# A change to a kernel

A Trainium2 kernel in Tile for eight cores. Each change is traced through the code before it is run; then its result is given, and at the end why.

## The inputs

From the reference program:

~~~python
D_MODEL = 1024
BATCH = 1
SEQ = 2048
DEPTH = 1
MIX_WIDTH = D_MODEL
GLA_HEADS = 4
GLA_DK = 64
GLA_DV = 128
GLA_QK = GLA_HEADS * GLA_DK
GLA_V = GLA_HEADS * GLA_DV
GLA_GATE_RANK = 16
GLA_GATE_NORM = 16.0
HGRN_HEADS = 4
HGRN_DF = 128
HGRN_DV = 128
HGRN_F = HGRN_HEADS * HGRN_DF
HGRN_V = HGRN_HEADS * HGRN_DV
D_FF = 4 * D_MODEL
CHUNK = 64
EPS = 1e-6
IN_SPLITS = (GLA_QK, GLA_QK, GLA_V, GLA_V, GLA_GATE_RANK, HGRN_F, HGRN_F, HGRN_V, HGRN_V)
IN_COLS = sum(IN_SPLITS)
kernel_name = "hybrid_gla_hgrn2_sandwich_block"
_drawn_inputs = setup_float32
def setup_float32(seed: int = 0) -> dict:
    key = jax.random.key(0)
    ks = jax.random.split(key, 16)
    f32 = jnp.float32
    def nrm(k, shape, fan_in):
        return jax.random.normal(k, shape, f32) * (fan_in ** -0.5)
    def gain(k, shape):
        return 1.0 + 0.02 * jax.random.normal(k, shape, f32)
    return {
        "x": jax.random.normal(ks[0], (BATCH, SEQ, D_MODEL), f32),
        "w_in": nrm(ks[1], (DEPTH, D_MODEL, IN_COLS), D_MODEL),
        "w_gk_up": nrm(ks[2], (DEPTH, GLA_GATE_RANK, GLA_QK), GLA_GATE_RANK),
        "b_gk": 0.02 * jax.random.normal(ks[3], (DEPTH, GLA_QK), f32),
        "gla_norm_w": gain(ks[4], (DEPTH, GLA_V)),
        "hgrn_norm_w": gain(ks[5], (DEPTH, HGRN_V)),
        "hgrn_lower_bounds": 0.01 * jax.random.normal(ks[6], (DEPTH + 1, HGRN_F), f32),
        "w_out": nrm(ks[7], (DEPTH, MIX_WIDTH, D_MODEL), MIX_WIDTH),
        "pre_mix_norm": gain(ks[8], (DEPTH, D_MODEL)),
        "post_mix_norm": gain(ks[9], (DEPTH, D_MODEL)),
        "pre_mlp_norm": gain(ks[10], (DEPTH, D_MODEL)),
        "post_mlp_norm": gain(ks[11], (DEPTH, D_MODEL)),
        "w_up": nrm(ks[12], (DEPTH, D_MODEL, D_FF), D_MODEL),
        "w_down": nrm(ks[13], (DEPTH, D_FF, D_MODEL), D_FF),
    }
def setup_float32(seed=0):
    import zlib
    import numpy as np
    out = dict(_drawn_inputs(seed))
    spreads = {}
    factors = {'b_gk': 8.0,
     'gla_norm_w': 74.749,
     'hgrn_norm_w': 70.787,
     'hgrn_lower_bounds': 56.634,
     'post_mix_norm': 10.173,
     'pre_mlp_norm': 41.018,
     'post_mlp_norm': 58.079}
    for name, (base, spread) in spreads.items():
        noise = np.random.default_rng([zlib.crc32(name.encode()), seed]).standard_normal(out[name].shape)
        drawn = base * np.exp(spread * noise) if base else spread * noise
        out[name] = __import__('jax').numpy.asarray(drawn.astype(out[name].dtype))
    for name, factor in factors.items():
        out[name] = (out[name] * factor).astype(out[name].dtype)
    return out
def setup_inputs():
    return {k: jnp.asarray(v).astype(jnp.bfloat16) for k, v in setup_float32(0).items()}
~~~

## The kernel

This version passes the check below. Parts that the changes do not touch are left out, as marked.

~~~python
import contextlib
import numpy as np
import concourse.bass as bass
from concourse import mybir
from concourse.replica_groups import get_cc_xor_peer_info
BF = mybir.dt.bfloat16
F32 = mybir.dt.float32
U16 = mybir.dt.uint16
AF = mybir.ActivationFunctionType
OP = mybir.AluOpType
EPS = 1e-6
GROUPS = [list(range(8))]
GMIN = -10.0
FMIN = float(np.exp(GMIN))
def input_shard_spec():
    return {"x": (None, ("core_a", "core_b", "hbm"), None)}
def kernel(tc, ins, outs):
    nc = tc.nc
    out = outs[0]
    w_in, w_out, w_up, w_dn = ins["w_in"][0], ins["w_out"][0], ins["w_up"][0], ins["w_down"][0]
    act, dve, pe, pool, sp = nc.scalar, nc.vector, nc.tensor, nc.gpsimd, nc.sync
    ENG = mybir.EngineType
# ... lines 23 to 34 left out
    with contextlib.ExitStack() as stack, tc.sbuf_pool(name="sb", bufs=1) as sb, tc.sbuf_pool(name="wp", bufs=8) as wp, \
            tc.sbuf_pool(name="tmp", bufs=2) as tp, tc.psum_pool(name="ps", bufs=4) as ps, \
            tc.manual_schedule(engines={ENG.PE, ENG.Activation, ENG.DVE, ENG.Pool, ENG.SP}):
        vra = sb.tile([8, 128], BF, name="vra")
        vrb = sb.tile([8, 128], BF, name="vrb")
        ident = sb.tile([128, 128], BF, name="ident")
        act.dma_start(out=ident[:], in_=ident_d[:, :])
        act.dma_start(out=vra[:], in_=ins["pre_mix_norm"][0].rearrange("(k p) -> k p", p=128))
        act.preload_act_table_set("natural_log_exp_and_others")
        exbl = sb.tile([128, 8, 12], BF, name="exbl")
        exall = sb.tile([128, 8, 768], BF, name="exall", tag="S1")
        cc = stack.enter_context(tc.collective(replica_groups=GROUPS, shared_outs=[exbl[:], exall[:]], sems=2))
        xt = [sb.tile([128, 1024], BF, name=f"xt{a}", tag=f"xt{a}") for a in range(2)]
        xv = ins["x"][0].rearrange("(a p) d -> a p d", p=128)
        sp.dma_start(out=xt[0][:], in_=xv[0])
        sp.dma_start(out=xt[1][:], in_=xv[1])
        pool.dma_start(out=vrb[:], in_=ins["hgrn_lower_bounds"].rearrange("l (k p) -> (l k) p", p=128))
        vr = sb.tile([18, 128], BF, name="vr")
        r0 = 0
        for nm, n in (("b_gk", 2), ("pre_mlp_norm", 8), ("gla_norm_w", 4), ("hgrn_norm_w", 4)):
            pool.dma_start(out=vr[r0:r0 + n, :], in_=ins[nm][0].rearrange("(k p) -> k p", p=128))
            r0 += n
        wtiles = {}
        def after(dma, dep):
            tc.add_manual_dep(dma.ins, dep.ins.name, mybir.DependencyInfo(mybir.DependencyClass.Sync, mybir.DependencyReason.DATA),
                              reason="keeps the DMA queues short ahead of an exchange")
        def wload(name, c0, n, splits=1, dep=None):
            t = wp.tile([128, 8, 512], BF, name="w", tag="w")
            st = n // splits
            for s in range(splits):
                d = sp.dma_start(out=t[:, :, s * st:(s + 1) * st],
                                 in_=w_in[:, c0 + s * st:c0 + (s + 1) * st].rearrange("(k p) c -> p k c", p=128))
                if dep is not None and s == 0:
                    after(d, dep)
            wtiles[name] = t
        wload("hf", 2064, 512, 2)
        wglr = sb.tile([128, 8, 16], BF, name="wglr")
        sp.dma_start(out=wglr[:], in_=w_in[:, 1536:1552].rearrange("(k p) c -> p k c", p=128))
        wgk = sb.tile([16, 256], BF, name="wgk")
        sp.dma_start(out=wgk[:], in_=ins["w_gk_up"][0])
        wload("qk", 0, 512)
        wload("gv", 512, 512)
        wload("hi", 2576, 512)
        pid = sp.partition_id()
        mrank = sb.tile([128, 8], F32, name="mrank")
        sp.dma_start(out=mrank[:], in_=rank_d[bass.ds(pid, 1)].rearrange("o p r -> (o p) r"))
        maskt = sb.tile([128, 128], U16, name="maskt")
        sp.dma_start(out=maskt[:], in_=mask_d[:, :])
        wload("hq", 1552, 512)
        wload("gg", 1024, 512)
        def load_more(dep):
            wo = []
            for i in range(2):
                t = wp.tile([128, 4, 1024], BF, name="w", tag="w")
                d = sp.dma_start(out=t[:], in_=w_out[i * 512:(i + 1) * 512, :].rearrange("(k p) c -> p k c", p=128))
                if i == 0:
                    after(d, dep)
                wo.append(t)
            pmx = sb.tile([128, 1024], BF, name="pmx")
            sp.dma_start(out=pmx[:], in_=ins["post_mix_norm"][0:1, :].to_broadcast([128, 1024]))
            pml = sb.tile([128, 1024], BF, name="pml")
            sp.dma_start(out=pml[:], in_=ins["post_mlp_norm"][0:1, :].to_broadcast([128, 1024]))
            xp1 = sb.tile([128, 1024], BF, name="xp1", tag="xt1")
            pmx1 = sb.tile([128, 512], BF, name="pmx1", tag="rB")
            pml1 = sb.tile([128, 512], BF, name="pml1", tag="zero")
            pair = sb.tile([128, 128], F32, name="pair", tag="rBh")
            sp.dma_start(out=pair[:], in_=pair_d[:, :])
            for h in range(2):
                rows, c = slice(h * 64, h * 64 + 64), slice(h * 512, h * 512 + 512)
                sp.dma_start(out=xp1[rows, :].rearrange("p (s c) -> p s c", s=2),
                             in_=ins["x"][0, 128:256, c].rearrange("(s t) c -> t s c", s=2))
                sp.dma_start(out=pmx1[rows, :], in_=ins["post_mix_norm"][0:1, c].to_broadcast([64, 512]))
                sp.dma_start(out=pml1[rows, :], in_=ins["post_mlp_norm"][0:1, c].to_broadcast([64, 512]))
            wu = []
            for i in range(8):
                t = wp.tile([128, 8, 512], BF, name="w", tag="w")
                sp.dma_start(out=t[:], in_=w_up[:, i * 512:(i + 1) * 512].rearrange("(k p) c -> p k c", p=128))
                wu.append(t)
            wd = []
            for i in range(8):
                t = wp.tile([128, 4, 1024], BF, name="w", tag="w")
                sp.dma_start(out=t[:], in_=w_dn[i * 512:(i + 1) * 512, :].rearrange("(k p) c -> p k c", p=128))
                wd.append(t)
            return wo, pmx, pml, wu, wd, xp1, pmx1, pml1, pair
        epsb = sb.tile([128, 1], F32, name="epsb")
        dve.memset(epsb[:], EPS)
        oneb = sb.tile([128, 1], F32, name="oneb")
        dve.memset(oneb[:], 1.0)
        ones = sb.tile([128, 128], BF, name="ones")
        dve.memset(ones[:], 1.0 / 128.0)
        zero = sb.tile([128, 256], F32, name="zero", tag="zero")
        dve.memset(zero[:], 0.0)
        warm = ps.tile([128, 256], F32, name="warm", tag="o", bufs=2)
        def warmup(n):
            for _ in range(n):
                pe.matmul(warm[:], lhsT=ones[:], rhs=zero[:].bitcast(BF)[:, 0:256], start=True, stop=True)
        warmup(11)
        sc_all = sb.tile([128, 3, 8, 128], BF, name="sc_all")
        for s in (0, 2):
            pool.memset(sc_all[:, s].bitcast(F32), 0.0)
        s0 = sb.tile([128, 8, 128], BF, name="s0")
        pool.memset(s0[:, 0:4, :].bitcast(F32), 0.0)
        ssx = sb.tile([128, 2, 2], F32, name="ssx")
        rx = sb.tile([128, 2], F32, name="rx")
        vT = sb.tile([128, 34], F32, name="vT")
        xrT = sb.tile([128, 8, 256], BF, name="xrT", tag="kdy")
        xnT = sb.tile([128, 8, 256], BF, name="xnT", tag="xnT")
        xps = {}
        def square_x(a):
            jk = tp.tile([128, 1024], BF, name="jk", tag="f2k", bufs=6)
            act.activation(jk[:, 0:512], xt[a][:, 0:512], AF.Square, accum_out=ssx[:, 0, a:a + 1])
            jk = tp.tile([128, 1024], BF, name="jk", tag="f2k", bufs=6)
            dve.scalar_tensor_tensor(out=jk[:, 512:], in0=xt[a][:, 512:], scalar=1.0, in1=xt[a][:, 512:], op0=OP.mult, op1=OP.mult,
                                     accum_out=ssx[:, 1, a:a + 1])
        def xevac_dve(a, k0, k1):
            dve.tensor_tensor(out=xrT[:, k0:k1, a * 128:(a + 1) * 128], in0=xps[a, k0 // 4][:, k0 % 4:k0 % 4 + k1 - k0],
                              in1=vT[:, k0:k1].unsqueeze(2).to_broadcast([128, k1 - k0, 128]), op=OP.mult)
        def xevac_act(a, k0, k1):
            for k in range(k0, k1):
                act.activation(xrT[:, k, a * 128:(a + 1) * 128], xps[a, k // 4][:, k % 4, :], AF.Copy, scale=vT[:, k:k + 1])
        vps = ps.tile([128, 8], BF, name="vps", tag="s", bufs=2)
        vpl = ps.tile([128, 8], BF, name="vpl", tag="s", bufs=2)
        for a in range(2):
            for hh in range(2):
                p = ps.tile([128, 4, 128], BF, name="xp", tag="z")
# ... lines 160 to 179 left out
        sm = sb.tile([128, 8, 4], F32, name="sm")
# ... lines 181 to 185 left out
        for a in range(2):
            dg = tp.tile([128, 128], BF, name="dg", tag="dg")
# ... lines 188 to 190 left out
        def zpair(wt, c0, xnT=xnT):
            p = ps.tile([128, 2, 256], F32, name="zp", tag="z")
            for j in range(2):
                for k in range(8):
                    pe.matmul(p[:, j, :], lhsT=wt[:, k, c0 + j * 128:c0 + (j + 1) * 128], rhs=xnT[:, k, :], start=(k == 0), stop=(k == 7))
            return p
        bT = sb.tile([128, 6, 256], F32, name="bT", tag="bT")
        kT = sb.tile([128, 6, 256], BF, name="kT")
        qT = sb.tile([128, 6, 256], BF, name="qT")
        gT = sb.tile([128, 6, 256], F32, name="gT", tag="xlt")
        sgf = []
        rB = sb.tile([128, 256], F32, name="rB", tag="rB")
        rBh = sb.tile([128, 256], BF, name="rBh", tag="rBh")
        for pr in range(2):
            p = zpair(wtiles["hf"], pr * 256, xrT)
            if pr == 0:
                rps = ps.tile([128, 256], F32, name="rps", tag="s", bufs=2)
                for a in range(2):
                    pe.matmul(rps[:, a * 128:(a + 1) * 128], lhsT=ones[:], rhs=dgx[a][:], start=True, stop=True)
                dve.tensor_scalar(out=rB[:], in0=rps[:], scalar1=128.0, scalar2=None, op0=OP.mult)
                act.activation(rBh[:], rB[:], AF.Copy)
            s = tp.tile([128, 2, 256], F32, name="sgf", tag="f2k", bufs=6)
            dve.tensor_tensor(out=s[:], in0=p[:], in1=rB[:].unsqueeze(1).to_broadcast([128, 2, 256]), op=OP.mult)
            act.activation(s[:], s[:], AF.Sigmoid)
            sgf.append(s)
            if pr == 0:
                for hh in range(2):
                    ks = slice(hh * 4, hh * 4 + 4)
                    dve.tensor_tensor(out=xnT[:, ks, :], in0=xrT[:, ks, :], in1=rBh[:].unsqueeze(1).to_broadcast([128, 4, 256]), op=OP.mult)
        dve.tensor_tensor(out=sm[:, 5, :], in0=sm[:, 3, :], in1=sm[:, 4, :], op=OP.add)
        dve.reciprocal(sm[:, 5, :], sm[:, 5, :])
        lb = sb.tile([128, 3, 4], F32, name="lb")
        dve.tensor_tensor(out=sm[:, 6, :], in0=sm[:, 3, :], in1=sm[:, 5, :], op=OP.mult)
        dve.tensor_scalar(out=lb[:, 0, :], in0=sm[:, 6, :], scalar1=FMIN, scalar2=None, op0=OP.max)
        dve.tensor_scalar(out=lb[:, 1, :], in0=sm[:, 6, :], scalar1=-1.0, scalar2=1.0, op0=OP.mult, op1=OP.add)
        dve.tensor_scalar(out=lb[:, 2, :], in0=sm[:, 6, :], scalar1=1.0, scalar2=-1.0, op0=OP.mult, op1=OP.add)
        for h in range(4):
            pool.tensor_scalar(out=kT[:, 2 + h, :], in0=sgf[h // 2][:, h % 2, :], scalar1=lb[:, 2, h:h + 1], scalar2=lb[:, 1, h:h + 1],
                               op0=OP.mult, op1=OP.add)
        act.preload_act_table_set("natural_log_exp_and_others")
        pg = ps.tile([16, 256], F32, name="pg", tag="s", bufs=2)
        for k in range(8):
            pe.matmul(pg[:], lhsT=wglr[:, k, :], rhs=xnT[:, k, :], start=(k == 0), stop=(k == 7))
        glrT = sb.tile([16, 256], BF, name="glrT")
        dve.tensor_copy(out=glrT[:], in_=pg[:])
        pk = zpair(wtiles["qk"], 256)
        vps2 = ps.tile([128, 18], BF, name="vps2", tag="s", bufs=2)
        pe.transpose(vps2[:], vr[:], ident[0:18, 0:18])
        dve.tensor_copy(out=vT[:, 24:26], in_=vps2[:, 0:2])
        dve.tensor_copy(out=vT[:, 8:24], in_=vps2[:, 2:18])
        pu = ps.tile([128, 2, 256], F32, name="pu", tag="s", bufs=2)
        for j in range(2):
            pe.matmul(pu[:, j, :], lhsT=wgk[:, j * 128:(j + 1) * 128], rhs=glrT[:], start=True, stop=True)
        def scan(t):
            return dve.tensor_tensor_scan(out=bT[:, t, :], data0=gT[:, t, :], data1=zero[:], initial=0.0, op0=OP.add, op1=OP.add)
        ua = sb.tile([128, 2, 256], F32, name="ua", tag="ua")
        um = sb.tile([128, 2, 256], F32, name="um", tag="um")
        b80 = sb.tile([128, 2], F32, name="b80")
        dve.tensor_scalar(out=b80[:], in0=vT[:, 24:26], scalar1=80.0, scalar2=None, op0=OP.add)
        for h in range(4):
            act.activation(gT[:, 2 + h, :], sgf[h // 2][:, h % 2, :], AF.Ln, bias=lb[:, 0, h:h + 1], scale=lb[:, 1, h:h + 1])
            scan(2 + h)
            if h == 0:
                for j in range(2):
                    dve.tensor_scalar(out=ua[:, j, :], in0=pu[:, j, :], scalar1=vT[:, 24 + j:25 + j], scalar2=-80.0, op0=OP.add, op1=OP.max)
        exb = sb.tile([128, 6], F32, name="exb")
        dve.tensor_copy(out=exb[:, 2:6], in_=bT[:, 2:6, 255])
        act.activation(ua[:], ua[:], AF.Exp, scale=-1.0)
        act.activation(ua[:], ua[:], AF.Ln, bias=oneb[:])
        for j in range(2):
            dve.tensor_scalar(out=um[:, j, :], in0=pu[:, j, :], scalar1=b80[:, j:j + 1], scalar2=0.0, op0=OP.add, op1=OP.min)
        dve.tensor_tensor(out=um[:], in0=um[:], in1=ua[:], op=OP.subtract)
        dve.tensor_scalar(out=gT[:, 0:2, :], in0=um[:], scalar1=1.0 / 16.0, scalar2=GMIN, op0=OP.mult, op1=OP.max)
        kd = sb.tile([128, 6, 256], BF, name="kd", tag="kdy")
        def kexp(t):
            act.activation(kd[:, t, :], bT[:, t, :], AF.Exp, bias=exb[:, t:t + 1], scale=-1.0)
        def kmul(t):
            dve.tensor_tensor(out=kd[:, t, :], in0=kd[:, t, :], in1=kT[:, t, :], op=OP.mult)
        act.copy(kT[:, 0:2, :], pk[:])
        pqz = zpair(wtiles["qk"], 0)
        for t in (2, 3, 4, 5):
# ... lines 272 to 279 left out
        exh = sb.tile([128, 12], BF, name="exh")
        dve.tensor_copy(out=exh[:, 0:6], in_=exb[:])
        dve.tensor_tensor(out=exh[:, 6:12], in0=exb[:], in1=exh[:, 0:6], op=OP.subtract)
        vt = sb.tile([128, 2, 1024], BF, name="vt", tag="vt")
        def values(gi, nm, eng, rows=(0, 1)):
            for a in rows:
                p = ps.tile([128, 512], F32, name="vp", tag="z")
                for k in range(8):
                    pe.matmul(p[:], lhsT=xnT[:, k, a * 128:(a + 1) * 128], rhs=wtiles[nm][:, k, :], start=(k == 0), stop=(k == 7))
                if eng is act:
                    act.copy(vt[:, a, gi * 512:(gi + 1) * 512], p[:])
                else:
                    dve.tensor_copy(out=vt[:, a, gi * 512:(gi + 1) * 512], in_=p[:])
        xlt = sb.tile([128, 4, 6, 256], BF, name="xlt", tag="xlt")
        dq = sb.tile([128, 3, 6, 256], BF, name="dq", tag="S0")
        qd, kg, qg = dq[:, 0], dq[:, 1], dq[:, 2]
        LV = (256, 128, 64, 32)
        xl = {l: xlt[:, li] for li, l in enumerate(LV)}
        HG, GL = slice(2, 6), slice(0, 2)
        fl = lambda ap: ap.rearrange("p t i -> p (t i)")
        last_rel = [None]
        def relative(ts, l, eng):
            n = ts.stop - ts.start
            if n == 2:
                d = tp.tile([128, 512], F32, name="relg", tag="f2k", bufs=6)
            else:
                d = tp.tile([128, 1024], F32, name="rel", tag="rel", bufs=3)
            bv = bT[:, ts, :].rearrange("p t (n l) -> p (t n) l", l=l)
            dv = d[:, 0:n * 256].rearrange("p (m l) -> p m l", l=l)
            m = n * 256 // l
            if l == 16:
                eng.tensor_tensor(out=dv, in0=bv, in1=bv[:, :, 7:8].to_broadcast([128, m, l]), op=OP.subtract)
            else:
                hl = l // 2
                ref = bv[:, :, hl - 1:hl].to_broadcast([128, m, hl])
                eng.tensor_tensor(out=dv[:, :, 0:hl], in0=ref, in1=bv[:, :, 0:hl], op=OP.subtract)
                last_rel[0] = eng.tensor_tensor(out=dv[:, :, hl:], in0=bv[:, :, hl:], in1=ref, op=OP.subtract)
            return d[:, 0:n * 256]
        def expo(ts, l, d):
            if l == 16:
                act.activation(fl(kg[:, ts, :]), d, AF.Exp, scale=-1.0)
                act.activation(fl(qd[:, ts, :]), d, AF.Exp)
            else:
                act.activation(fl(xl[l][:, ts, :]), d, AF.Exp)
        def times(ts, l, half):
            src = (kT, qT)[half]
            if l == 16:
                o = (kg, qd)[half]
                dve.tensor_tensor(out=fl(o[:, ts, :]), in0=fl(o[:, ts, :]), in1=fl(src[:, ts, :]), op=OP.mult)
            elif l == 0:
                dve.tensor_tensor(out=fl(qg[:, ts, :]), in0=fl(qg[:, ts, :]), in1=fl(src[:, ts, :]), op=OP.mult)
            else:
                hl = l // 2
                c = slice(half * hl, half * hl + hl)
                xv = xl[l][:, ts, :].rearrange("p t (n l) -> p (t n) l", l=l)[:, :, c]
                sv = src[:, ts, :].rearrange("p t (n l) -> p (t n) l", l=l)[:, :, c]
                dve.tensor_tensor(out=xv, in0=xv, in1=sv, op=OP.mult)
        relh = {l: relative(HG, l, pool) for l in (16, 32, 64)}
        inc0 = cc.remote_dma_broadcast_einops(exbl[:], exh[:], remote_sem=cc.sems[0], repeat="R p f -> S p R f")
        act.activation(qT[:, 0:2, :], pqz[:], AF.Copy, scale=0.125)
        values(0, "gv", act)
        act.activation(fl(kg[:, HG, :]), relh[16], AF.Exp, scale=-1.0)
        for t in (0, 1):
            kexp(t)
            kmul(t)
        act.activation(fl(qd[:, HG, :]), relh[16], AF.Exp)
        ex = sb.tile([128, 768], BF, name="ex")
        ktok = sb.tile([128, 6, 2, 128], BF, name="ktok")
        dgs = sb.tile([128, 6, 7, 128], BF, name="dgs", tag="dgs")
        bm = sb.tile([128, 15, 6], F32, name="bm")
        bm2 = sb.tile([128, 12, 6], F32, name="bm2")
        lw = sb.tile([128, 7, 6], F32, name="lw")
        def ktrans(pr):
            pt = ps.tile([128, 2, 2, 128], BF, name="ptk", tag="o", bufs=2)
            for j in range(2):
                for a in range(2):
                    pe.transpose(pt[:, j, a, :], kd[:, pr * 2 + j, a * 128:(a + 1) * 128], ident[:])
            dve.tensor_copy(out=ktok[:, pr * 2:pr * 2 + 2], in_=pt[:])
        def states(g0, gts):
            pst = ps.tile([128, 4, 128], F32, name="pst", tag="s", bufs=2)
            for i, t in enumerate(gts):
                if t >= 2:
                    h = t + 2
                    for a in range(2):
                        pe.matmul(pst[:, i, :], lhsT=ktok[:, t, a, :], rhs=vt[:, a, h * 128:(h + 1) * 128], start=(a == 0), stop=(a == 1))
                else:
                    for q in range(2):
                        for a in range(2):
                            h = 2 * t + q
                            pe.matmul(pst[q * 64:(q + 1) * 64, i, :], lhsT=ktok[:, t, a, q * 64:(q + 1) * 64],
                                      rhs=vt[:, a, h * 128:(h + 1) * 128], start=(a == 0), stop=(a == 1))
            n = len(gts)
            return dve.tensor_copy(out=ex[:, g0 * 128:(g0 + n) * 128].rearrange("p (t v) -> p t v", v=128), in_=pst[:, 0:n, :])
        values(1, "hi", dve, (0,))
        ktrans(1)
# ... lines 375 to 383 left out
        cc.wait_inc(cc.sems[0], inc0, acquire=[exbl[:]])
        wload("hg", 3088, 512, 1, pool.memset(bm[:, 8:15, :], 0.0))
        pool.tensor_tensor(out=bm[:, 0:8, :], in0=exbl[:, :, 0:6], in1=exbl[:, :, 6:12], op=OP.add)
        pool.tensor_tensor(out=bm[:, 0:8, :], in0=bm[:, 0:8, :], in1=mrank[:].unsqueeze(2).to_broadcast([128, 8, 6]), op=OP.mult)
        pool.tensor_tensor(out=bm2[:], in0=bm[:, 0:12, :], in1=bm[:, 1:13, :], op=OP.add)
        pool.tensor_tensor(out=bm[:, 0:10, :], in0=bm2[:, 0:10, :], in1=bm2[:, 2:12, :], op=OP.add)
        pool.tensor_tensor(out=lw[:], in0=bm[:, 1:8, :], in1=bm[:, 5:12, :], op=OP.add)
        act.activation(lw[:], lw[:], AF.Exp)
        relh[128] = relative(HG, 128, pool)
        pool.tensor_tensor(out=lw[:], in0=lw[:], in1=mrank[:, 0:7].unsqueeze(2).to_broadcast([128, 7, 6]), op=OP.mult)
        relh[256] = relative(HG, 256, pool)
        inc1 = cc.remote_dma_broadcast_einops(exall[:], ex[:], remote_sem=cc.sems[1], repeat="R p f -> S p R f")
        wo, pmx, pml, wu, wd, xp1, pmx1, pml1, pair = load_more(ex_done)
        relg[32] = relative(GL, 32, dve)
        relg[64] = relative(GL, 64, dve)
        cc.wait_inc(cc.sems[1], inc1, acquire=[exall[:]])
        for t in range(6):
            pool.tensor_tensor(out=dgs[:, t], in0=ident[:].unsqueeze(1).to_broadcast([128, 7, 128]),
                               in1=lw[:, :, t:t + 1].to_broadcast([128, 7, 128]), op=OP.mult)
        expo(HG, 128, relh[128])
        expo(GL, 32, relg[32])
        expo(GL, 64, relg[64])
        relg[128] = relative(GL, 128, dve)
        relg[256] = relative(GL, 256, dve)
        expo(HG, 256, relh[256])
# ... lines 409 to 422 left out
        act.preload_act_table_set("silu_and_others")
        for pr in range(2):
            p = zpair(wtiles["hq"], pr * 256)
            act.activation(qT[:, 2 + pr * 2:4 + pr * 2, :], p[:], AF.Silu)
        sg = sb.tile([128, 8, 256], BF, name="sg", tag="sgt")
        def gates(gi, nm, pr):
            p = zpair(wtiles[nm], pr * 256)
            h = gi * 4 + pr * 2
            act.activation(sg[:, h:h + 2, :], p[:], AF.Silu)
            for j in range(2):
                act.activation(sg[:, h + j, :], sg[:, h + j, :], AF.Copy, scale=vT[:, 16 + h + j:17 + h + j])
        def hslice(h):
            if h < 4:
                return h // 2, slice(64 * (h % 2), 64 * (h % 2) + 64)
            return h - 2, slice(0, 128)
        def scores(tiles, dst):
            p = ps.tile([128, 4, 128], F32, name="scp", tag="s", bufs=2)
            for i, (slot, h) in enumerate(tiles):
                t, pr = hslice(h)
                if slot == 1:
                    pe.matmul(p[:, i, :], lhsT=xl[256][pr, t, 0:128], rhs=xl[256][pr, t, 128:256], start=True, stop=True)
                else:
                    o0 = slot * 64
                    pe.matmul(p[:, i, :], lhsT=kg[pr, t, o0:o0 + 128], rhs=qd[pr, t, o0:o0 + 128], start=True, stop=True)
            for l in (32, 64, 128):
                hl = l // 2
                for i, (slot, h) in enumerate(tiles):
                    t, pr = hslice(h)
                    for m in range(128 // l if slot != 1 else 0):
                        b0 = m * l
                        o0 = slot * 64 + b0
                        pe.matmul(p[b0:b0 + hl, i, b0 + hl:b0 + l], lhsT=xl[l][pr, t, o0:o0 + hl],
                                  rhs=xl[l][pr, t, o0 + hl:o0 + l], start=True, stop=True)
            n = len(tiles)
            if tiles[0][0] == 1:
                dve.tensor_copy(out=dst, in_=p[:, 0:n, :])
            else:
                src = p[:, 0:n, :]
                if len(dst.shape) == 4:
                    src = src.rearrange("p (s h) i -> p s h i", s=2)
                    m = maskt[:].unsqueeze(1).unsqueeze(1).to_broadcast([128, 2, 2, 128])
                else:
                    m = maskt[:].unsqueeze(1).to_broadcast([128, n, 128])
                dve.copy_predicated(dst, m, src)
        def scores_gla(q):
            scores([(s, h) for s in (0, 2) for h in (q, q + 2)], sc_all[:, 0:3:2, q:4:2, :])
        def scores_gla_cross(q):
            scores([(1, h) for h in (q, q + 2)], sc_all[:, 1, q:4:2, :])
        def scores_hgrn(slot):
            scores([(slot, h) for h in range(4, 8)], sc_all[:, slot, 4:8, :])
        def carry(g0, gts):
            pc = ps.tile([128, 4, 128], F32, name="pc", tag="o", bufs=2)
            for i, t in enumerate(gts):
                for r in range(7):
                    pe.matmul(pc[:, i, :], lhsT=dgs[:, t, r, :], rhs=exall[:, r, t * 128:(t + 1) * 128], start=(r == 0), stop=(r == 6))
            if g0 == 2:
                act.copy(s0[:, 4:8, :], pc[:])
            else:
                for q in range(2):
                    act.copy(s0[64 * q:64 * q + 64, q:4:2, :], pc[64 * q:64 * q + 64, 0:2, :])
        gates(0, "gg", 0)
        for l in (16, 32, 64, 128, 0, 256):
            times(HG, l, 1)
        gates(0, "gg", 1)
        scores_gla(0)
        scores_gla(1)
        gates(1, "hg", 0)
        scores_gla_cross(0)
        scores_gla_cross(1)
        carry(0, (0, 1))
        gates(1, "hg", 1)
        act.preload_act_table_set("natural_log_exp_and_others")
        scores_hgrn(0)
        carry(2, (2, 3, 4, 5))
        stack.close()
        yT = sb.tile([128, 8, 256], BF, name="yT", tag="kdy")
        PO = {}
        def attend(a, g):
            po = ps.tile([128, 4, 128], F32, name="po", tag="z")
            c = slice(a * 128, a * 128 + 128)
            for i in range(4):
                h = g * 4 + i
                t, pr = hslice(h)
                for n, slot in enumerate(((0,), (1, 2))[a]):
                    pe.matmul(po[:, i, :], lhsT=vt[:, n, h * 128:(h + 1) * 128], rhs=sc_all[:, slot, h, :], start=(n == 0), stop=False)
                pe.matmul(po[:, i, :], lhsT=s0[:, h, :], rhs=qg[:, t, c], start=False, stop=True)
            sq = tp.tile([128, 512], BF, name="sq", tag="b1k", bufs=6)
            act.activation(sq[:], po[:].rearrange("p j i -> p (j i)"), AF.Square)
            PO[a, g] = (po, sq)
        def headnorm(a, g):
            po, sq = PO[a, g]
            pss = ps.tile([128, 512], F32, name="pss", tag="o", bufs=2)
            pe.matmul(pss[:], lhsT=ones[:], rhs=sq[:], start=True, stop=True)
            ln = tp.tile([128, 512], F32, name="ln", tag="f2k", bufs=6)
            act.activation(ln[:], pss[:], AF.Ln, bias=epsb[:])
            rs = tp.tile([128, 512], BF, name="rs", tag="b1k", bufs=6)
            act.activation(rs[:], ln[:], AF.Exp, scale=-0.5)
            gs = tp.tile([128, 4, 128], BF, name="gs", tag="b1k", bufs=6)
            c = slice(a * 128, a * 128 + 128)
            hs = slice(g * 4, g * 4 + 4)
            dve.tensor_tensor(out=gs[:], in0=rs[:].rearrange("p (j i) -> p j i", i=128), in1=sg[:, hs, c], op=OP.mult)
            dve.tensor_tensor(out=yT[:, hs, c], in0=po[:], in1=gs[:], op=OP.mult)
        mixp = {}
        def mixout(a, g, halves=(0, 1)):
            for hh in halves:
                if (a, hh) not in mixp:
                    mixp[a, hh] = ps.tile([128, 512], F32, name="mixp", tag=("s", "z")[a], bufs=(2, 4)[a])
                for k in range(g * 4, g * 4 + 4):
                    if a == 0:
                        pe.matmul(mixp[a, hh][:], lhsT=yT[:, k, 0:128], rhs=wo[g][:, k % 4, hh * 512:(hh + 1) * 512],
                                  start=(k == 0), stop=(k == 7))
                    else:
                        for e in range(2):
                            pe.matmul(mixp[a, hh][e * 64:e * 64 + 64, :], lhsT=yT[:, k, 128 + hh * 64:192 + hh * 64],
                                      rhs=wo[g][:, k % 4, e * 512:(e + 1) * 512], start=(k == 0), stop=(k == 7))
        attend(0, 0)
        attend(0, 1)
        scores_hgrn(2)
        scores_hgrn(1)
        headnorm(0, 0)
        headnorm(0, 1)
        attend(1, 0)
        attend(1, 1)
        mixout(0, 0, (0,))
        headnorm(1, 0)
        mixout(0, 0, (1,))
        headnorm(1, 1)
        mixout(0, 1)
        hres, hnT = [None, None], [None, None]
        l2s = [sb.tile([128, 1 + a], F32, name=f"l2{a}") for a in range(2)]
        r4s = [sb.tile([128, 1 + a], F32, name=f"r4{a}") for a in range(2)]
        HB = [sb.tile([128, 1024], BF, name=f"hb{a}", tag=("kT", "qT")[a]) for a in range(2)]
        xr = (xt[0], xp1)
        def pieces(a):
            return [(hh, slice(hh * 512, hh * 512 + 512), hh if a else 0) for hh in range(2)]
        def rowsum(a, ssp):
            if a == 0:
                ss = tp.tile([128, 1], F32, name="ss", tag="ss", bufs=4)
                dve.tensor_tensor(out=ss[:], in0=ssp[:, 0:1], in1=ssp[:, 1:2], op=OP.add)
                return ss[:]
            pp = ps.tile([128, 2], F32, name="pp", tag="o", bufs=2)
            pe.matmul(pp[:], lhsT=pair[:], rhs=ssp[:, 0:2], start=True, stop=True)
            return pp[:]
        def res_a(a):
            ssp = tp.tile([128, 2], F32, name="ssp", tag="ssp", bufs=4)
            mw = [tp.tile([128, 512], F32, name="mw", tag="f2k", bufs=6) for hh in range(2)]
            for hh, c, _ in pieces(a):
                q = tp.tile([128, 512], BF, name="jk2", tag="b1k", bufs=6)
                act.activation(q[:], mixp[a, hh][:], AF.Square, accum_out=ssp[:, hh:hh + 1])
                dve.tensor_tensor(out=mw[hh][:], in0=mixp[a, hh][:], in1=pmx1[:] if a else pmx[:, c], op=OP.mult)
            return mw, ssp
        def res_a2(a, mw, ssp):
            ss = rowsum(a, ssp)
            l = tp.tile([128, 2], F32, name="lnv", tag="lnv", bufs=4)
            r = tp.tile([128, 2], F32, name="rst", tag="rst", bufs=4)
            act.activation(l[:, 0:1 + a], ss, AF.Ln, bias=epsb[:], scale=1.0 / 1024)
            act.activation(r[:, 0:1 + a], l[:, 0:1 + a], AF.Exp, scale=-0.5)
            for hh, c, s in pieces(a):
                dve.scalar_tensor_tensor(out=HB[a][:, c], in0=mw[hh][:], scalar=r[:, s:s + 1], in1=xr[a][:, c], op0=OP.mult, op1=OP.add)
            return mw, r
        def res_b(a):
            ht = sb.tile([128, 8, 128], BF, name=f"hnT{a}", tag=("ua", "um")[a])
            for hh in range(2):
                pt = ps.tile([128, 4, 128], BF, name="pt", tag="o", bufs=2)
                for k in range(4):
                    pe.transpose(pt[:, k, :], HB[a][:, (hh * 4 + k) * 128:(hh * 4 + k + 1) * 128], ident[:])
                if a == 0:
                    dve.tensor_tensor(out=ht[:, hh * 4:hh * 4 + 4, :], in0=pt[:],
# ... lines 591 to 596 left out
        def res_c(a, mw, r):
            hr = sb.tile([128, 1024], F32, name=f"hr{a}", tag=("xnT", "sgt")[a])
            for hh, c, s in pieces(a):
                dve.scalar_tensor_tensor(out=hr[:, c], in0=mw[hh][:], scalar=r[:, s:s + 1], in1=xr[a][:, c], op0=OP.mult, op1=OP.add)
            hres[a] = hr
        def res_d(a):
            ssp = tp.tile([128, 2], F32, name="ssp", tag="ssp", bufs=4)
            for hh, c, _ in pieces(a):
                jk = tp.tile([128, 1024], BF, name="jk", tag="f2k", bufs=6)
                act.activation(jk[:, 0:512], hres[a][:, c], AF.Square, accum_out=ssp[:, hh:hh + 1])
            return ssp
        def res_d2(a, ssp):
            ss = rowsum(a, ssp)
            act.activation(l2s[a][:], ss, AF.Ln, bias=epsb[:], scale=1.0 / 1024)
            act.activation(r4s[a][:], l2s[a][:], AF.Exp, scale=-2.0)
            dve.tensor_scalar(out=r4s[a][:], in0=r4s[a][:], scalar1=1.0 / 1024, scalar2=None, op0=OP.mult)
            dve.tensor_scalar(out=l2s[a][:], in0=l2s[a][:], scalar1=-1.0, scalar2=None, op0=OP.mult)
        uT = [sb.tile([128, 32, 128], BF, name=f"uT{a}", tag=("xlt", "bT")[a]) for a in range(2)]
        def up(a, i):
            p = ps.tile([128, 4, 128], F32, name="up", tag="z")
            for f in range(4):
                for k in range(8):
                    pe.matmul(p[:, f, :], lhsT=wu[i][:, k, f * 128:(f + 1) * 128], rhs=hnT[a][:, k, :], start=(k == 0), stop=(k == 7))
            rl = tp.tile([128, 4, 128], BF, name="rl", tag="b1k", bufs=6)
            act.activation(rl[:], p[:], AF.Relu)
            dve.tensor_tensor(out=uT[a][:, i * 4:i * 4 + 4, :], in0=rl[:], in1=rl[:], op=OP.mult)
# ... lines 623 to 641 left out
        stage = [sb.tile([128, 8, n], BF, name=f"stage{i}", tag=t) for i, (n, t) in enumerate(((1024, "S0"), (512, "dgs"), (512, "S1")))]
# ... lines 643 to 651 left out
        PARTS = ((0, ((0, 512), (512, 1024)), ((0, 1024),)),
                 (1, ((0, 512),), ((0, 512),)),
                 (1, ((0, 384), (384, 512)), ((0, 256), (256, 512))))
        with tc.collective(replica_groups=GROUPS, shared_outs=[s[:] for s in stage], sems=4) as cc:
            first, nsem = True, 0
            mwd = sb.tile([128, 1024], F32, name="mwd", tag="vt")
            def finish_part(part):
# ... lines 659 to 664 left out
                else:
                    ss = ps.tile([128, 1], F32, name="pp", tag="z")
# ... lines 667 to 669 left out
                l = tp.tile([128, 2], F32, name="lnv", tag="lnv", bufs=4)
                act.activation(l[:, 0:1], ss, AF.Ln, bias=epsb[:], scale=r4s[a][:, s:s + 1])
                r = tp.tile([128, 2], F32, name="rst", tag="rst", bufs=4)
# ... lines 673 to 695 left out
            ssps = [tp.tile([128, 4], F32, name="sspd", tag="sspd", bufs=3) for _ in PARTS]
            for part, (a, cols, pcs) in enumerate(PARTS):
                s = max(part - 1, 0)
                for i, (c0, c1) in enumerate(cols):
                    p = ps.tile([128, 512], F32, name="dnp", tag=("s", "o")[i], bufs=2)
# ... lines 701 to 711 left out
                    q = tp.tile([128, 512], BF, name="jk2", tag="b1k", bufs=6)
# ... lines 713 to 717 left out
~~~

## The check

Each version is built for the chip and then run in the instruction-level simulator with its race detector on. The run must end, and the outputs must be finite and agree with the reference within bounds. A version can fail by a data race, a semaphore race, a deadlock, NaN or inf, wrong values, a read of memory that it has not written, or a refusal by the build. The simulator fills memory that was never written with NaN and refuses most reads of bytes that still belong to an earlier tile. Tile gives a tile its slot at its first write; tiles of one tag take their slots in the order in which the code first writes them, while other ready work may be reordered; a deadlock over slots is found when the kernel is built. The race detector takes semaphore waits and drains, with what follows from them, as order. Queue order serves between TensorE's matmuls and transposes, except in the row-tile case below; on another engine it does not order a compute instruction's write after an earlier compute instruction's read, whatever the distance. It also counts as data races, when nothing orders them, two engines on one PSUM bank and 32-partition quadrant, reads included; two matmuls from different row tiles of one tiling mode into one bank and quadrant; and two Pool instructions in which different Q7 cores both read or both write the same 16 partitions, the cores being counted from each operand's start partition. A wait on an engine's compute instruction covers its earlier compute instructions. Most reads of SBUF or PSUM bytes last written under another tensor's name are refused, padding included.

## Change 1, to the kernel above

~~~diff
--- before.py
+++ after.py
@@ -68,11 +68,14 @@
                     after(d, dep)
             wtiles[name] = t
         wload("hf", 2064, 512, 2)
-        wglr = sb.tile([128, 8, 16], BF, name="wglr")
-        sp.dma_start(out=wglr[:], in_=w_in[:, 1536:1552].rearrange("(k p) c -> p k c", p=128))
-        wgk = sb.tile([16, 256], BF, name="wgk")
-        sp.dma_start(out=wgk[:], in_=ins["w_gk_up"][0])
+        wglr = sb.tile([128, 8, 32], BF, name="wglr")
+        dve.memset(wglr[:].bitcast(F32), 0.0)
+        sp.dma_start(out=wglr[:, :, 0:16], in_=w_in[:, 1536:1552].rearrange("(k p) c -> p k c", p=128))
+        wgk = sb.tile([128, 256], BF, name="wgk")
+        dve.memset(wgk[:].bitcast(F32), 0.0)
         wload("qk", 0, 512)
+        for j in range(4):
+            sp.dma_start(out=wgk[j * 32:j * 32 + 16, :], in_=ins["w_gk_up"][0])
         wload("gv", 512, 512)
         wload("hi", 2576, 512)
         pid = sp.partition_id()
@@ -228,10 +231,11 @@
             pool.tensor_scalar(out=kT[:, 2 + h, :], in0=sgf[h // 2][:, h % 2, :], scalar1=lb[:, 2, h:h + 1], scalar2=lb[:, 1, h:h + 1],
                                op0=OP.mult, op1=OP.add)
         act.preload_act_table_set("natural_log_exp_and_others")
-        pg = ps.tile([16, 256], F32, name="pg", tag="s", bufs=2)
+        pg = ps.tile([128, 256], F32, name="pg", tag="s", bufs=2)
         for k in range(8):
-            pe.matmul(pg[:], lhsT=wglr[:, k, :], rhs=xnT[:, k, :], start=(k == 0), stop=(k == 7))
-        glrT = sb.tile([16, 256], BF, name="glrT")
+            j = k % 4
+            pe.matmul(pg[j * 32:j * 32 + 32, :], lhsT=wglr[:, k, :], rhs=xnT[:, k, :], start=(k < 4), stop=(k >= 4))
+        glrT = sb.tile([128, 256], BF, name="glrT")
         dve.tensor_copy(out=glrT[:], in_=pg[:])
         pk = zpair(wtiles["qk"], 256)
         vps2 = ps.tile([128, 18], BF, name="vps2", tag="s", bufs=2)
@@ -345,7 +349,6 @@
         act.activation(fl(qd[:, HG, :]), relh[16], AF.Exp)
         ex = sb.tile([128, 768], BF, name="ex")
         ktok = sb.tile([128, 6, 2, 128], BF, name="ktok")
-        dgs = sb.tile([128, 6, 7, 128], BF, name="dgs", tag="dgs")
         bm = sb.tile([128, 15, 6], F32, name="bm")
         bm2 = sb.tile([128, 12, 6], F32, name="bm2")
         lw = sb.tile([128, 7, 6], F32, name="lw")
@@ -396,10 +399,36 @@
         wo, pmx, pml, wu, wd, xp1, pmx1, pml1, pair = load_more(ex_done)
         relg[32] = relative(GL, 32, dve)
         relg[64] = relative(GL, 64, dve)
+        dgs = sb.tile([128, 7, 128], BF, name="dgs", tag="dgs")
+        pool.tensor_tensor(out=dgs[:], in0=ident[:].unsqueeze(1).to_broadcast([128, 7, 128]),
+                           in1=lw[:, :, 3:4].to_broadcast([128, 7, 128]), op=OP.mult)
         cc.wait_inc(cc.sems[1], inc1, acquire=[exall[:]])
-        for t in range(6):
-            pool.tensor_tensor(out=dgs[:, t], in0=ident[:].unsqueeze(1).to_broadcast([128, 7, 128]),
-                               in1=lw[:, :, t:t + 1].to_broadcast([128, 7, 128]), op=OP.mult)
+        acc = sb.tile([128, 2, 128], F32, name="acc", tag="acc")
+        def carry_dve(t):
+            for r in range(7):
+                src, w, o = exall[:, r, t * 128:(t + 1) * 128], lw[:, r, t:t + 1], acc[:, t % 2]
+                if r == 0:
+                    dve.tensor_scalar(out=o, in0=src, scalar1=w, scalar2=None, op0=OP.mult)
+                else:
+                    dve.scalar_tensor_tensor(out=o if r < 6 else s0[:, t + 2, :], in0=src, scalar=w, in1=o, op0=OP.mult, op1=OP.add)
+        def carry_pool(t):
+            pr = tp.tile([128, 8, 128], F32, name="rel", tag="rel", bufs=3)
+            pool.tensor_tensor(out=pr[:, 0:7], in0=exall[:, 0:7, t * 128:(t + 1) * 128], in1=lw[:, :, t:t + 1].to_broadcast([128, 7, 128]), op=OP.mult)
+            pool.tensor_tensor(out=pr[:, 0:3], in0=pr[:, 0:3], in1=pr[:, 3:6], op=OP.add)
+            pool.tensor_tensor(out=pr[:, 0:2], in0=pr[:, 0:2], in1=pr[:, 2:7:4], op=OP.add)
+            if t < 2:
+                for q in range(2):
+                    rows = slice(64 * q, 64 * q + 64)
+                    pool.tensor_tensor(out=s0[rows, 2 * t + q, :], in0=pr[rows, 0], in1=pr[rows, 1], op=OP.add)
+            else:
+                pool.tensor_tensor(out=s0[:, t + 2, :], in0=pr[:, 0], in1=pr[:, 1], op=OP.add)
+        def carry_pe(t):
+            pc = ps.tile([128, 128], F32, name="pc", tag="o", bufs=2)
+            for r in range(7):
+                pe.matmul(pc[:], lhsT=dgs[:, r, :], rhs=exall[:, r, t * 128:(t + 1) * 128], start=(r == 0), stop=(r == 6))
+            act.copy(s0[:, t + 2, :], pc[:])
+        for t in (0, 1, 2):
+            carry_pool(t)
         expo(HG, 128, relh[128])
         expo(GL, 32, relg[32])
         expo(GL, 64, relg[64])
@@ -435,9 +464,10 @@
             if h < 4:
                 return h // 2, slice(64 * (h % 2), 64 * (h % 2) + 64)
             return h - 2, slice(0, 128)
-        def scores(tiles, dst):
-            p = ps.tile([128, 4, 128], F32, name="scp", tag="s", bufs=2)
-            for i, (slot, h) in enumerate(tiles):
+        def scores(*groups):
+            banks = [ps.tile([128, 4, 128], F32, name="scp", tag="s", bufs=2) for _ in groups]
+            flat = [(p, i, tiles[i]) for i in range(len(groups[0][0])) for p, (tiles, _) in zip(banks, groups)]
+            for p, i, (slot, h) in flat:
                 t, pr = hslice(h)
                 if slot == 1:
                     pe.matmul(p[:, i, :], lhsT=xl[256][pr, t, 0:128], rhs=xl[256][pr, t, 128:256], start=True, stop=True)
@@ -446,54 +476,46 @@
                     pe.matmul(p[:, i, :], lhsT=kg[pr, t, o0:o0 + 128], rhs=qd[pr, t, o0:o0 + 128], start=True, stop=True)
             for l in (32, 64, 128):
                 hl = l // 2
-                for i, (slot, h) in enumerate(tiles):
-                    t, pr = hslice(h)
-                    for m in range(128 // l if slot != 1 else 0):
+                for m in range(128 // l):
+                    for p, i, (slot, h) in flat:
+                        if slot == 1:
+                            continue
+                        t, pr = hslice(h)
                         b0 = m * l
                         o0 = slot * 64 + b0
                         pe.matmul(p[b0:b0 + hl, i, b0 + hl:b0 + l], lhsT=xl[l][pr, t, o0:o0 + hl],
                                   rhs=xl[l][pr, t, o0 + hl:o0 + l], start=True, stop=True)
-            n = len(tiles)
-            if tiles[0][0] == 1:
-                dve.tensor_copy(out=dst, in_=p[:, 0:n, :])
-            else:
-                src = p[:, 0:n, :]
-                if len(dst.shape) == 4:
-                    src = src.rearrange("p (s h) i -> p s h i", s=2)
-                    m = maskt[:].unsqueeze(1).unsqueeze(1).to_broadcast([128, 2, 2, 128])
+            for p, (tiles, dst) in zip(banks, groups):
+                n = len(tiles)
+                if tiles[0][0] == 1:
+                    dve.tensor_copy(out=dst, in_=p[:, 0:n, :])
                 else:
-                    m = maskt[:].unsqueeze(1).to_broadcast([128, n, 128])
-                dve.copy_predicated(dst, m, src)
-        def scores_gla(q):
-            scores([(s, h) for s in (0, 2) for h in (q, q + 2)], sc_all[:, 0:3:2, q:4:2, :])
-        def scores_gla_cross(q):
-            scores([(1, h) for h in (q, q + 2)], sc_all[:, 1, q:4:2, :])
+                    src = p[:, 0:n, :]
+                    if len(dst.shape) == 4:
+                        src = src.rearrange("p (s h) i -> p s h i", s=2)
+                        m = maskt[:].unsqueeze(1).unsqueeze(1).to_broadcast([128, 2, 2, 128])
+                    else:
+                        m = maskt[:].unsqueeze(1).to_broadcast([128, n, 128])
+                    dve.copy_predicated(dst, m, src)
+        def scores_gla():
+            scores(*[([(s, h) for s in (0, 2) for h in (q, q + 2)], sc_all[:, 0:3:2, q:4:2, :]) for q in range(2)])
+        def scores_gla_cross():
+            scores(*[([(1, h) for h in (q, q + 2)], sc_all[:, 1, q:4:2, :]) for q in range(2)])
         def scores_hgrn(slot):
-            scores([(slot, h) for h in range(4, 8)], sc_all[:, slot, 4:8, :])
-        def carry(g0, gts):
-            pc = ps.tile([128, 4, 128], F32, name="pc", tag="o", bufs=2)
-            for i, t in enumerate(gts):
-                for r in range(7):
-                    pe.matmul(pc[:, i, :], lhsT=dgs[:, t, r, :], rhs=exall[:, r, t * 128:(t + 1) * 128], start=(r == 0), stop=(r == 6))
-            if g0 == 2:
-                act.copy(s0[:, 4:8, :], pc[:])
-            else:
-                for q in range(2):
-                    act.copy(s0[64 * q:64 * q + 64, q:4:2, :], pc[64 * q:64 * q + 64, 0:2, :])
+            scores(([(slot, h) for h in range(4, 8)], sc_all[:, slot, 4:8, :]))
         gates(0, "gg", 0)
         for l in (16, 32, 64, 128, 0, 256):
             times(HG, l, 1)
         gates(0, "gg", 1)
-        scores_gla(0)
-        scores_gla(1)
+        scores_gla()
         gates(1, "hg", 0)
-        scores_gla_cross(0)
-        scores_gla_cross(1)
-        carry(0, (0, 1))
+        scores_gla_cross()
+        carry_dve(4)
+        carry_dve(5)
         gates(1, "hg", 1)
         act.preload_act_table_set("natural_log_exp_and_others")
         scores_hgrn(0)
-        carry(2, (2, 3, 4, 5))
+        carry_pe(3)
         stack.close()
         yT = sb.tile([128, 8, 256], BF, name="yT", tag="kdy")
         PO = {}
@@ -509,7 +531,7 @@
             sq = tp.tile([128, 512], BF, name="sq", tag="b1k", bufs=6)
             act.activation(sq[:], po[:].rearrange("p j i -> p (j i)"), AF.Square)
             PO[a, g] = (po, sq)
-        def headnorm(a, g):
+        def headsum(a, g):
             po, sq = PO[a, g]
             pss = ps.tile([128, 512], F32, name="pss", tag="o", bufs=2)
             pe.matmul(pss[:], lhsT=ones[:], rhs=sq[:], start=True, stop=True)
@@ -517,6 +539,9 @@
             act.activation(ln[:], pss[:], AF.Ln, bias=epsb[:])
             rs = tp.tile([128, 512], BF, name="rs", tag="b1k", bufs=6)
             act.activation(rs[:], ln[:], AF.Exp, scale=-0.5)
+            PO[a, g] = (po, rs)
+        def headnorm(a, g):
+            po, rs = PO[a, g]
             gs = tp.tile([128, 4, 128], BF, name="gs", tag="b1k", bufs=6)
             c = slice(a * 128, a * 128 + 128)
             hs = slice(g * 4, g * 4 + 4)
@@ -538,14 +563,18 @@
         attend(0, 0)
         attend(0, 1)
         scores_hgrn(2)
+        headsum(0, 0)
         scores_hgrn(1)
+        headsum(0, 1)
         headnorm(0, 0)
         headnorm(0, 1)
         attend(1, 0)
         attend(1, 1)
         mixout(0, 0, (0,))
+        headsum(1, 0)
         headnorm(1, 0)
         mixout(0, 0, (1,))
+        headsum(1, 1)
         headnorm(1, 1)
         mixout(0, 1)
         hres, hnT = [None, None], [None, None]
~~~

### Trace

1. The diff, hunk by hunk.
   - Loads: `wglr` becomes [128,8,32] and `wgk` [128,256]. Both get a DVE memset; `wgk` then gets four 16-row DMAs.
   - `pg` becomes [128,256] (tag "s") and is built in four column tiles. `glrT` becomes [128,256].
   - `dgs` shrinks to [128,7,128] (tag "dgs") and holds only column 3 of `lw`. New: `acc` and three carry routes, on Pool (`pr`, tag "rel"), DVE and PE.
   - `scores` takes several groups, with one "s" bank each and interleaved matmuls.
   - `carry` is replaced by `carry_dve(4)`, `carry_dve(5)` and `carry_pe(3)`; `carry_pool` runs for t = 0, 1, 2.
   - `headnorm` is split into `headsum` and `headnorm`; `headsum(0, ·)` moves earlier.

2. Gate weights. `dve.memset(wglr[:].bitcast(F32), 0.0)` covers 8·16 words, all 512 bytes. The DMA then fills columns 0:16, so columns 16:32 are zero. `wgk` rows 32j to 32j+15 hold `w_gk_up`, and rows 32j+16 to 32j+31 stay zero. Each DMA overlaps its memset, so Tile orders the pair. Every row read later has a writer under its own name.

3. `pg` accumulation. k=0 writes rows 0:32 with start, k=1 rows 32:64, k=2 rows 64:96, k=3 rows 96:128. k=4 adds to rows 0:32 and k=7 to rows 96:128. Could the start of k=1 erase the partial sum of k=0? The Trainium skill's PSUM page limits the clear to the written 32-partition quadrants of the bank, and each j has its own quadrant, so k=4 finds its bits set. K is 128 rows throughout, so no two row tiles meet. `glrT` row 32j+c holds the share of k=j and k=j+4, and `pu` contracts 128 rows against the repeated `wgk`, giving the full sum. Rounding the four shares to bf16 separately costs little.

4. Space. Tag "dgs" was 6·7·128·2 = 10752 bytes. Its largest tile is now stage 1, 8·512·2 = 8192. `acc` adds 1024 and `wglr` adds 256. The total falls.

5. Which head gets which carry? `hslice` gives t = h-2 for h ≥ 4. t=2 goes to `s0` slot 4 on Pool, t=3 to slot 5 on PE with `dgs` built from `lw[:, :, 3:4]`, and t=4 and 5 to slots 6 and 7 on DVE. For t<2 the old `s0[64q.., q:4:2]` put tile t in slot 2t+q, and the new line writes `2 * t + q`. All six are covered, and the unused halves of slots 0 to 3 keep the Pool memset.

6. Pool's sum for one t. Products sit in `pr` 0..6. After the first add: 0+3, 1+4, 2+5, with 6 alone. `pr[:, 2:7:4]` selects 2 and 6, so pr0 = 0+3+2+5 and pr1 = 1+4+6. Seven terms, each once. Index 7 is neither written nor read.

7. `carry_dve`. r=0 writes `acc[:, t % 2]`, r=1..5 update it in place, and r=6 writes bf16 into `s0`. t=4 uses acc 0 and t=5 uses acc 1. The scalar `lw[:, r, t:t+1]` is [128,1]. All operands start at partition 0, so the start quadrants agree. Same-engine dependences on `acc` are tracked by overlap.

8. Slots of "rel", three of 4096 bytes. relh[16], [32] and [64] take them, then [128] and [256], then three `pr`. The later `pr` tiles can take the slots of relh[128] and relh[256], freed by `expo(HG, 128, ...)` and `expo(HG, 256, ...)`, written further down. Is that a cycle? Those run on ACT, and the printed ACT work up to them needs DVE results and earlier Pool results, none from `carry_pool`. Lines 409 to 422 are left out. No cycle shows.

9. exall readers. `cc.wait_inc(cc.sems[1], inc1, acquire=[exall[:]])` still precedes all of them. The `dgs` build that moved ahead of it reads only `ident` and `lw`. All readers come before `stack.close()`.

10. Pool neighbours around the half-height writes. For t=0 the tail is A: `s0[0:64, 0]` from `pr[0:64]`, then B: `s0[64:128, 1]` from `pr[64:128]`. Next is C, the first line of `carry_pool(1)`: 128 rows of `exall` and `lw` into the second `pr`. Cores are counted from each operand's start partition. In B, core 0 therefore reads and writes partitions 64–79, core 1 80–95, up to core 3 on 112–127. In C those groups belong to cores 4 to 7. So different cores read, and different cores write, the same 16 partitions.

11. Does a wait order B before C? C reads `exall` (acquired earlier) and `lw` (written earlier), and writes a `pr` tile sharing no bytes with B's operands if it takes the slot of relh[128]. Its slot wait then falls on ACT's `expo(HG, 128, ...)`, which does not depend on B. Reuse of the first `pr` slot would make C wait for B, yet two other slots come free through ACT. The Trainium skill's GPSIMD page says consecutive Pool instructions are no barrier between cores: a core starts the next instruction once its own share is done. Nothing printed orders the pair.

12. Extent. A and B use cores 0–3 on different partitions, so that pair is clean. The add ahead of them writes `pr`, which both read, so a wait stands there. C's successor reads C's output and its wait on C also covers B. That leaves B against C, repeated from t=1 to t=2. Every other printed Pool compute operand starts at partition 0, so this pattern is new.

13. `scores` interleaved. With q=0 all tiles use rows 0:64 and land in bank p0. With q=1 they use rows 64:128 and land in p1. Different row tiles now alternate; do they share a bank? `flat` pairs each p with its own group, so each bank sees one row tile. For l=32, m=0..3 writes p[0:16], p[32:48], p[64:80], p[96:112], the same set as before and after the full 128-row matmul. Two "s" banks suffice: both are evacuated before the cross call takes two.

14. Head norms. Tag "b1k" order is sq, sq, rs, rs, gs, gs, and then the a=1 tiles. By the seventh, the first sq has been read by `headsum(0, 0)`. "z" holds at most four `po`, as before. `pss` in "o" is freed by the Ln of the same call.

15. Weighing. Arithmetic, space, slots and the TensorE changes close on quoted lines. The remaining fault is B against C in `carry_pool`, where the 64:128 operands shift the Q7 cores and no wait stands between. The forecast is a data race there. The doubt is whether Tile itself adds a wait for this core shift; the Trainium skill does not say.

Verdict before the run: it fails with a data race (chance of passing: 40 in 100).

### Result

The version passed the check.

## Why change 1 passed

A near version was refused by the build:

~~~text
ValueError: I-586: Engine Pool is invalid for TensorScalarPtr instruction. Must be DVE. A scalar_tensor_tensor runs only on the Vector engine (DVE), and the compiler refuses the program. Use nc.vector.scalar_tensor_tensor
~~~

From that version to this one (the hunks that bear on the fault; one other is left out):

~~~diff
--- before.py
+++ after.py
@@ -400,20 +400,34 @@
         relg[32] = relative(GL, 32, dve)
         relg[64] = relative(GL, 64, dve)
+        dgs = sb.tile([128, 7, 128], BF, name="dgs", tag="dgs")
+        pool.tensor_tensor(out=dgs[:], in0=ident[:].unsqueeze(1).to_broadcast([128, 7, 128]),
+                           in1=lw[:, :, 3:4].to_broadcast([128, 7, 128]), op=OP.mult)
         cc.wait_inc(cc.sems[1], inc1, acquire=[exall[:]])
-        acc = sb.tile([128, 6, 128], F32, name="acc", tag="dgs")
-        def carry(eng, t):
+        acc = sb.tile([128, 2, 128], F32, name="acc", tag="acc")
+        def carry_dve(t):
             for r in range(7):
-                src, w = exall[:, r, t * 128:(t + 1) * 128], lw[:, r, t:t + 1]
+                src, w, o = exall[:, r, t * 128:(t + 1) * 128], lw[:, r, t:t + 1], acc[:, t % 2]
                 if r == 0:
-                    eng.tensor_scalar(out=acc[:, t], in0=src, scalar1=w, scalar2=None, op0=OP.mult)
-                elif r < 6:
-                    eng.scalar_tensor_tensor(out=acc[:, t], in0=src, scalar=w, in1=acc[:, t], op0=OP.mult, op1=OP.add)
+                    dve.tensor_scalar(out=o, in0=src, scalar1=w, scalar2=None, op0=OP.mult)
                 else:
-                    for q in range(2 if t < 2 else 1):
-                        rows = slice(64 * q, 64 * q + 64) if t < 2 else slice(0, 128)
-                        h = 2 * t + q if t < 2 else t + 2
-                        eng.scalar_tensor_tensor(out=s0[rows, h, :], in0=src[rows], scalar=w[rows], in1=acc[rows, t], op0=OP.mult, op1=OP.add)
-        for t in (0, 1, 2, 3):
-            carry(pool, t)
+                    dve.scalar_tensor_tensor(out=o if r < 6 else s0[:, t + 2, :], in0=src, scalar=w, in1=o, op0=OP.mult, op1=OP.add)
+        def carry_pool(t):
+            pr = tp.tile([128, 8, 128], F32, name="rel", tag="rel", bufs=3)
+            pool.tensor_tensor(out=pr[:, 0:7], in0=exall[:, 0:7, t * 128:(t + 1) * 128], in1=lw[:, :, t:t + 1].to_broadcast([128, 7, 128]), op=OP.mult)
+            pool.tensor_tensor(out=pr[:, 0:3], in0=pr[:, 0:3], in1=pr[:, 3:6], op=OP.add)
+            pool.tensor_tensor(out=pr[:, 0:2], in0=pr[:, 0:2], in1=pr[:, 2:7:4], op=OP.add)
+            if t < 2:
+                for q in range(2):
+                    rows = slice(64 * q, 64 * q + 64)
+                    pool.tensor_tensor(out=s0[rows, 2 * t + q, :], in0=pr[rows, 0], in1=pr[rows, 1], op=OP.add)
+            else:
+                pool.tensor_tensor(out=s0[:, t + 2, :], in0=pr[:, 0], in1=pr[:, 1], op=OP.add)
+        def carry_pe(t):
+            pc = ps.tile([128, 128], F32, name="pc", tag="o", bufs=2)
+            for r in range(7):
+                pe.matmul(pc[:], lhsT=dgs[:, r, :], rhs=exall[:, r, t * 128:(t + 1) * 128], start=(r == 0), stop=(r == 6))
+            act.copy(s0[:, t + 2, :], pc[:])
+        for t in (0, 1, 2):
+            carry_pool(t)
         expo(HG, 128, relh[128])
         expo(GL, 32, relg[32])
~~~

The riskiest place is `carry_pool`, in what Pool may execute and in how its half-height adds sit in the queue.

The near version sent `carry(pool, t)` for t = 0 to 3 through `eng.scalar_tensor_tensor`. The build refused it: "A scalar_tensor_tensor runs only on the Vector engine (DVE)". That rule comes from the message. The passing version splits the work by engine. `carry_pool` uses `pool.tensor_tensor` alone, with the weights broadcast by `lw[:, :, t:t + 1].to_broadcast([128, 7, 128])`. `carry_dve` keeps the fused form on DVE, and t = 3 moves to TensorE. The Pool sum holds: pr0 = 0+3+2+5 and pr1 = 1+4+6, seven terms once each.

The second risk is `s0[rows, 2 * t + q, :]` for q = 1. Its operands start at partition 64, so cores 0–3 serve partitions 64–127, and the next Pool product serves those partitions with cores 4–7. No printed line orders the two, and the two share no bytes if that `pr` has another slot. The run reported no race. The check counts such a pair whether or not the two share bytes, so the pass means that a wait orders them. Either Tile generated one for the core shift or it came with reuse of the earlier `pr` slot; no printed line shows which.

The rest closes on printed lines: the `pg` column tiles sit in separate quadrants, and each `scp` bank sees one row tile.

On a chip. No chip run of this version is shown, and a pass in the simulator leaves that open.

The trace in hindsight. Step 11 went wrong, and step 15 took its verdict from it. It found no printed wait between `pool.tensor_tensor(out=s0[rows, 2 * t + q, :], ...)` with q = 1 and the next product into `pr`, and treated that absence as a missing order. Tile generates the semaphores, so a wait need not appear as a line. The slot argument itself holds: a wait on `expo(HG, 128, relh[128])` does not cover the half-height add. Step 10 is right that different cores meet on the same partitions, and the check counts such a pair when nothing orders it; what steps 11 and 15 lacked was any ground for saying that no generated wait orders it.

No step asked whether the new Pool instructions are legal, although that is where the near version broke. Step 6 checked only the arithmetic of `carry_pool`; its operations are all `tensor_tensor`, which the Trainium skill describes on GPSIMD.

The counts in steps 3, 4, 6 and 13 hold on recount.

To carry over. When arithmetic moves from TensorE to Pool, check each instruction kind against what Pool accepts: `scalar_tensor_tensor` is DVE only. For half-height Pool operands under Tile, an order that no printed line gives leaves a race possible, not certain.
